# A change to a kernel

A Trainium2 kernel in raw Bass. Each change is traced through the code before it is run; then its result is given, and at the end why.

## The inputs

From the reference program:

~~~python
D_MODEL = 1024
BATCH = 1
SEQ = 512
DEPTH = 1
CHUNK = 64
Q_BLOCK = 128
SB_HEADS = 8
SB_HEAD_DIM = 64
SB_WIDTH = SB_HEADS * SB_HEAD_DIM
GLA_HEADS = 4
GLA_KEY_WIDTH = D_MODEL // 2
GLA_VALUE_WIDTH = D_MODEL
GLA_DK = GLA_KEY_WIDTH // GLA_HEADS
GLA_DV = GLA_VALUE_WIDTH // GLA_HEADS
GLA_GATE_RANK = 16
GLA_GATE_TAU = 16.0
D_FF = 4 * D_MODEL
EPS = 1e-6
SPLIT_SIZES = (SB_WIDTH, SB_WIDTH, SB_WIDTH,
               GLA_KEY_WIDTH, GLA_KEY_WIDTH, GLA_VALUE_WIDTH, GLA_VALUE_WIDTH, GLA_GATE_RANK,
               D_MODEL, D_MODEL)
D_IN = 3 * SB_WIDTH + 2 * GLA_KEY_WIDTH + 2 * GLA_VALUE_WIDTH + GLA_GATE_RANK + 2 * D_MODEL
DEPTH_2 = 2
N_MIXERS = 2
HEAD_DIM = 64
V_DIM = 2 * HEAD_DIM
N_HEADS = D_MODEL // V_DIM
QK_WIDTH = N_HEADS * 2 * HEAD_DIM
V_WIDTH = N_HEADS * V_DIM
ROT_DIM = HEAD_DIM // 4
ROPE_THETA = 500000.0
CONV_WIDTH = 3
CONV_DIM = D_MODEL
D_FF_2 = 4 * D_MODEL
N_ATTN = (DEPTH_2 + 1) // 2
N_CONV = DEPTH_2 // 2
def setup_inputs(seed=0):
    out = dict(first_inputs(seed))
    for name, value in second_inputs(seed + 1).items():
        if name != "x":
            out[name + "_2"] = value
    return out
def setup_inputs(seed=0):
    import zlib
    import numpy as np
    out = dict(_drawn_inputs(seed))
    spreads = {}
    factors = {'norm_mix': 2.86,
     'b_gate_up': 3.639,
     'gla_norm': 21.0,
     'norm_mlp': 25.29,
     'attn_lambda_q2_2': 8.0,
     'attn_lambda_k2_2': 7.622,
     'attn_subln_g_2': 11.337,
     'norm_mlp_pre_2': 2.909,
     'norm_mlp_post_2': 3.159,
     'attn_lambda_q1_2': 64.0,
     'attn_lambda_k1_2': 8.0,
     'norm_mixer_post_2': 2.866}
    for name, (base, spread) in spreads.items():
        noise = np.random.default_rng([zlib.crc32(name.encode()), seed]).standard_normal(out[name].shape)
        drawn = base * np.exp(spread * noise) if base else spread * noise
        out[name] = __import__('jax').numpy.asarray(drawn.astype(out[name].dtype))
    for name, factor in factors.items():
        out[name] = (out[name] * factor).astype(out[name].dtype)
    return out
~~~

## The kernel

This version passes the check below. Parts that the changes do not touch are left out, as marked.

~~~python
from contextlib import ExitStack
import numpy as np
import concourse.bass as bass
from concourse import mybir
F32 = mybir.dt.float32
F32R = mybir.dt.float32r
BF16 = mybir.dt.bfloat16
U8 = mybir.dt.uint8
ALU = mybir.AluOpType
ACT = mybir.ActivationFunctionType
AX = mybir.AxisListType
P = 128
SEQ = 512
D = 1024
TT = SEQ // P
# ... lines 16 to 20 left out
SB_HEADS, SB_DIM = 8, 64
# ... lines 22 to 45 left out
class Phase:
    def __init__(self, name, blocks, quads=2, woven=False):
        self.name, self.blocks, self.quads, self.woven = name, blocks, quads, woven
        self.q = self.b = 0
WOVEN = ("g_qk", "g_v", "gate_sb", "proj_sb", "g_out", "gate_gla")
MLPS = ("mlp0", "mlp1", "mlp2")
def plan():
    names = [Phase("sb_qk", 2), Phase("sb_v", 1), Phase("g_qk", 2, 2, True), Phase("g_v", 2, 2, True),
             Phase("gate_sb", 2, 2, True), Phase("proj_sb", 2, 1, True), Phase("g_out", 2, 2, True),
             Phase("gate_gla", 2, 2, True), Phase("proj_gla", 2),
# ... lines 56 to 58 left out
    for ph in names:
        ph.q, ph.b = q, b
        if ph.name in MLPS:
# ... lines 62 to 69 left out
        elif not ph.woven:
# ... lines 71 to 96 left out
def build(nc, w, out):
    ph, n_quads, n_blocks = plan()
    ctx = ExitStack()
    with ctx:
# ... lines 101 to 110 left out
        a_hi = sb("a_hi", [P, KT, SEQ], F32R)
# ... lines 112 to 137 left out
        ps = ctx.enter_context(nc.psum_tensor("ps", [P, 8, 512], F32))
# ... lines 139 to 168 left out
        sb_own = [t % 2 == 1 or t == 0 for t in range(SB_HEADS)]
# ... lines 170 to 174 left out
        sbv_hi = arena_r[:, 0:2048].rearrange("p (a b) -> p a b", a=TT)
        sbv_lo = arena_r[:, 2048:4096].rearrange("p (a b) -> p a b", a=TT)
        o_sb = tmp4
        o_hi, o_lo = sbv_hi, sbv_lo
# ... lines 179 to 240 left out
        quad_done = sem("quad_done")
        turned = sem("turned")
# ... lines 243 to 249 left out
        banks_free = sem("banks_free")
# ... lines 251 to 264 left out
        qkv_hi, osb_hi, osb_lo = sem("qkv_hi"), sem("osb_hi"), sem("osb_lo")
        sb_pv, osb_out = sem("sb_pv"), sem("osb_out")
# ... lines 267 to 302 left out
        bank_done, bank_free, u_out, u_read, silu_done = sem("bank_done"), sem("bank_free"), sem("u_out"), sem("u_read"), sem("silu_done")
# ... lines 304 to 368 left out
        woven = [(name, blk) for name in WOVEN for blk in range(ph[name].blocks)]
        woven_quads = [(g, qi) for g, (name, blk) in enumerate(woven) for qi in range(ph[name].quads)]
        first_woven = ph[WOVEN[0]].q
        def bank_made(eng, g, j):
            name, blk = woven[g]
# ... lines 374 to 377 left out
        def group_moved(eng, g):
            if g == len(woven) - 1:
                eng.wait_ge(banks_free, ph["proj_gla"].b)
            else:
                eng.wait_ge(bank_free, 4 * (g + 1))
# ... lines 383 to 404 left out
        def quad_at(p, blk, qi):
            return p.q + blk * p.quads + qi
# ... lines 407 to 421 left out
        def _(sp):
# ... lines 423 to 426 left out
            def load_quad(p, blk, u, qi, src):
                load_raw(quad_at(p, blk, qi), src(blk, qi))
# ... lines 429 to 472 left out
            stream("sb_v", cols(w_in, C_SBV))
# ... lines 474 to 479 left out
            stream("proj_gla", cols(w["w_proj_gla"][0]))
# ... lines 481 to 509 left out
        def _(pool):
# ... lines 511 to 570 left out
            def level_diff(n):
                h = 1 << n
                pool.wait_ge(sb_pv, 6 if n == 0 else SB_HEADS)
# ... lines 574 to 582 left out
            for t in range(SB_HEADS - 1):
# ... lines 584 to 586 left out
            sb_after(SB_HEADS - 1)
# ... lines 588 to 646 left out
        def _(pe):
            mm = nc.tensor.matmul
            def gemm(name, operand, token_major, waits=None, ordered=None, begun=False):
                p = ph[name]
                hi, lo = operand
                def one(blk, u):
# ... lines 653 to 658 left out
                    if not (isinstance(blk_no, int) and blk_no < 2):
                        pe.wait_ge(banks_free, blk_no - 1)
                    for qi in range(p.quads):
                        n, s = quad_at(p, blk, qi), slot_of(p, u, qi)
# ... lines 663 to 671 left out
            def ordered_block(p, blk, u, hi, lo, name, n=None):
                bank0 = 4 * ((p.b + u) % 2)
                n = quad_at(p, blk, 0) if n is None else n
                pe.wait_ge(banks_free, p.b + blk - 1)
# ... lines 676 to 729 left out
            def half_pass(s, qi, bank0, half, x, js=range(4)):
                left, right = ((w_hi, a_hi), (w_hi, a_lo), (w_lo, a_hi))[x]
                ts_ = slice(SEQ // 2 * half, SEQ // 2 * (half + 1))
                for j in js:
                    for a in range(QUAD):
                        last = mm(ps[:, bank0 + j, ts_], left[:, s, a, P * j:P * (j + 1)], right[:, QUAD * qi + a, ts_],
                                  start=(half == 0 and qi == 0 and a == 0 and x == 0), stop=False, skip_group_check=True)
                return last
# ... lines 738 to 775 left out
            def begin(name, p, early=False):
                bank0 = 4 * (p.b % 2)
                s0, s1 = slot_of(p, 0, 0), slot_of(p, 0, 1)
                pe.wait_ge(hi_ready, p.q + 1)
                pe.wait_ge(turned_hi, turn_base[name] + 3)
                half_pass(s0, 0, bank0, 0, 0, (0, 1))
                pe.wait_ge(turned_lo, turn_base[name] + 4)
                half_pass(s0, 0, bank0, 0, 0, (2, 3))
                half_pass(s0, 0, bank0, 0, 1)
                pe.wait_ge(lo_ready, p.q + 1)
                half_pass(s0, 0, bank0, 0, 2)
                pe.wait_ge(hi_ready, p.q + 2)
                half_pass(s1, 1, bank0, 0, 0)
                half_pass(s1, 1, bank0, 0, 1)
                pe.wait_ge(banks_free, after_block[name])
# ... lines 791 to 794 left out
                half_pass(s1, 1, bank0, 0, 2)
# ... lines 796 to 798 left out
                half_pass(s0, 0, bank0, 1, 0)
                pe.wait_ge(turned_lo, turn_base[name] + 8)
                half_pass(s0, 0, bank0, 1, 1)
                half_pass(s0, 0, bank0, 1, 2).then_inc(quad_done, 1)
                for x in range(3):
                    last = half_pass(s1, 1, bank0, 1, x)
                last.then_inc(quad_done, 1)
            def begin_unscaled(name, p, js, others):
                bank0 = 4 * (p.b % 2)
                s0, s1 = slot_of(p, 0, 0), slot_of(p, 0, 1)
                pe.wait_ge(hi_ready, p.q + 1)
                pe.wait_ge(turned_hi, turn_base[name] + 3)
                half_pass(s0, 0, bank0, 0, 0, js)
                pe.wait_ge(turned_lo, turn_base[name] + 4)
                half_pass(s0, 0, bank0, 0, 0, others)
                half_pass(s0, 0, bank0, 0, 1)
                pe.wait_ge(lo_ready, p.q + 1)
                half_pass(s0, 0, bank0, 0, 2)
                pe.wait_ge(hi_ready, p.q + 2)
                half_pass(s1, 1, bank0, 0, 0)
                pe.wait_ge(banks_free, after_block[name])
                turn_tile(name, 2)
                half_pass(s1, 1, bank0, 0, 1)
                pe.wait_ge(lo_ready, p.q + 2)
                half_pass(s1, 1, bank0, 0, 2, (0, 1))
                turn_tile(name, 3)
                half_pass(s1, 1, bank0, 0, 2, (2, 3))
                pe.wait_ge(turned_hi, turn_base[name] + 7)
                half_pass(s0, 0, bank0, 1, 0)
                pe.wait_ge(turned_lo, turn_base[name] + 8)
                half_pass(s0, 0, bank0, 1, 1)
                half_pass(s0, 0, bank0, 1, 2).then_inc(quad_done, 1)
                for x in range(3):
                    last = half_pass(s1, 1, bank0, 1, x)
# ... lines 833 to 855 left out
            def up_quad(name, r, k):
                p, n = ph[name], item(name, r, f"u{k}")
                bank0 = 4 * ((p.b + k // 2) % 2)
                if k % 2 == 0:
                    if r:
                        pe.wait_ge(y_added, ADDS * (FAST * MLPS.index(name) + r) - (0 if k else 2))
                    else:
                        pe.wait_ge(banks_free, p.b)
# ... lines 864 to 895 left out
            def mlp(name, following, chunks):
# ... lines 897 to 902 left out
                pe.wait_ge(banks_free, p.b + 1)
# ... lines 904 to 916 left out
            p = ph["sb_v"]
            for qi in range(2):
                pe.wait_ge(a_ready, QUAD * (qi + 1))
                pe.wait_ge(lo_ready, p.q + qi + 1)
                if qi == 0:
                    pe.wait_ge(banks_free, p.b - 1)
                multiply(hi=a_hi, lo=a_lo, s=slot_of(p, 0, qi), qi=qi, bank0=4 * (p.b % 2), quads=2,
                         token_major=True).then_inc(quad_done, 1)
                if qi == 0:
                    pe.wait_ge(banks_free, p.b)
# ... lines 927 to 929 left out
            def woven_piece(m, j):
                n = first_woven + m
                g, qi = woven_quads[m]
                name, blk = woven[g]
# ... lines 934 to 937 left out
                if qi == 0:
                    if g == 0:
                        pe.wait_ge(banks_free, ph["sb_v"].b + 1)
                    else:
                        pe.wait_ge(bank_free, 4 * (g - 1) + j + 1)
# ... lines 943 to 958 left out
            def feed(k):
                for c in range(fed[0], fed[0] + k):
                    woven_piece(c // 4, c % 4)
                fed[0] += k
            pe.wait_ge(banks_free, ph["sb_v"].b)
# ... lines 964 to 988 left out
            def sb_values(t):
                pe.wait_ge(sbw_lo, t + 1)
                if t:
                    pe.wait_ge(osb_out, t)
# ... lines 993 to 995 left out
                for j in range(TT):
                    ws = slice(COL[j], COL[j] + SEQ - P * j)
                    for x, (v_, w_) in enumerate(((sbv_hi, sb_whi), (sbv_hi, sb_wlo[t]), (sbv_lo, sb_whi))):
# ... lines 999 to 1005 left out
                        last = mm(ps[:, SIDE], low_w[:, k], right[:, k], start=(k == 0 and x == 0), stop=(k == KT - 1 and x == 1))
                last.then_inc(low_mm, 1)
            def gate_up(h):
                if h:
                    pe.wait_ge(u_out, h)
                else:
                    pe.wait_ge(low_out, 2)
                    pe.wait_ge(low_rest, 1)
                    pe.wait_ge(up_lo, 1)
                mm(ps[:, SIDE], up_w[:, GLA_DK * h:GLA_DK * (h + 1)], low_t, start=True, stop=True).then_inc(up_mm, 1)
            sb_scores(0)
            pe.wait_ge(gains_out, 1)
            gate_low()
            for h in range(GLA_HEADS):
                feed(1)
                gate_up(h)
            for t in range(SB_HEADS):
                if t:
                    feed(4)
                sb_sums(t)
                feed(1)
                if t < SB_HEADS - 1:
                    sb_scores(t + 1)
                feed(1)
                sb_values(t)
            def level(n):
                if n:
                    pe.wait_ge(g_fac, n)
# ... lines 1034 to 1042 stand in the diff
            def state_parts(c, col):
                for h in range(GLA_HEADS):
                    m = 3 * h + c
                    last = mm(psf[:, col + GLA_DV * h:col + GLA_DV * (h + 1)], g_kt[:, P * m:P * (m + 1)],
                              x_tm[:, c, GLA_DV * h:GLA_DV * (h + 1)], start=True, stop=True)
                return last
            def gla_out(c):
                pe.wait_ge(st_ready, min(c + 2, 3))
                if c >= 2:
                    pe.wait_ge(go_out, c - 1)
                for h in range(GLA_HEADS):
                    dst = ps[:, 6 - 2 * (c % 2) + h // 2, GLA_DV * (h % 2):GLA_DV * (h % 2 + 1)]
                    col = SEQ * h + P * c
                    last = mm(dst, g_at[:, col:col + P], x_tm[:, c, GLA_DV * h:GLA_DV * (h + 1)], start=True, stop=(c == 0))
                    if c:
                        last = mm(dst, g_q[:, col:col + P], g_state[c - 1][:, GLA_DV * h:GLA_DV * (h + 1)], start=False, stop=True)
                last.then_inc(go_mm, 1)
            def gla_turn(i):
                pe.wait_ge(gout_ready, i + 1)
                if i < 2:
                    pe.wait_ge(go_out, i + 3)
                else:
                    pe.wait_ge(turned_lo, turn_base["o_gla"] + 2 * (i - 2) + 2)
                for half in range(2):
                    for a in range(4):
                        k = 4 * half + a
                        last = nc.tensor.transpose(ps[:, 6 - 2 * (i % 2) + half, P * a:P * (a + 1)], silu[:, i, P * k:P * (k + 1)], ident)
                    last.then_inc(turned, 1)
            for n in range(LEVELS):
                level(n)
                feed(4)
            level(LEVELS)
            feed(2)
            pe.wait_ge(kd_ready, 1)
            pe.wait_ge(g_sel, LEVELS + 1)
            for m in range(12):
                col = SEQ * (m // 3) + P * (m % 3)
                last = nc.tensor.transpose(psf[:, 2048 + P * m:2048 + P * (m + 1)], g_k[:, col:col + P], ident)
            last.then_inc(kd_turned, 1)
            feed(2)
            pe.wait_ge(kd_out, 1)
            state_parts(0, 2048)
            state_parts(1, 3072).then_inc(st_mm, 1)
            feed(2)
            pe.wait_ge(st_ready, 1)
            state_parts(2, 2048).then_inc(st_mm, 1)
            feed(1)
            gla_out(0)
            gla_out(1)
# ... lines 1092 to 1106 stand in the diff
            gla_turn(3)
            pe.wait_ge(lo_ready, p.q + 1)
            half_pass(s0, 0, bank0, 0, 2)
            pe.wait_ge(turned_hi, turn_base["o_gla"] + 8)
            half_pass(s0, 0, bank0, 1, 0)
            pe.wait_ge(turned_lo, turn_base["o_gla"] + 8)
            half_pass(s0, 0, bank0, 1, 1)
            half_pass(s0, 0, bank0, 1, 2).then_inc(quad_done, 1)
            pe.wait_ge(lo_ready, p.q + 2)
            multiply(a_hi, a_lo, slot_of(p, 0, 1), 1, bank0, 2, False, True).then_inc(quad_done, 1)
            gemm("proj_gla", A, False, begun=True)
            gemm("w_out", H, True, lambda blk, qi: [(chunk_lo, 2 * qi + 2)], "h_mlp0")
            begin("h_mlp0", ph["mlp0"], True)
            mlp("mlp0", "h_mix1", 4)
            pair_w = [[z_[:, u].rearrange("p a n -> p (a n)").rearrange("p (k n) -> p k n", k=KT) for z_ in (w_hi, w_lo)]
                      for u in range(2)]
            def pair_pass(z_, half, x, fs=range(2)):
                ts_ = slice(SEQ // 2 * half, SEQ // 2 * (half + 1))
                wh, wl = pair_w[(first_pair + z_) % 2]
                left, right = ((wh, a_hi), (wh, a_lo), (wl, a_hi))[x]
                for f in fs:
                    for k in range(KT):
                        last = mm(ps[:, 2 * z_ + f, ts_], left[:, k, P * f:P * (f + 1)], right[:, k, ts_],
                                  start=(half == 0 and k == 0 and x == 0), stop=True, skip_group_check=True)
                return last
            assert after_block["h_mix1"] % 2 == 0
            pe.wait_ge(hi_ready, first_pair + 1)
            pe.wait_ge(turned_hi, turn_base["h_mix1"] + 4)
# ... lines 1135 to 1142 left out
            pe.wait_ge(banks_free, after_block["h_mix1"])
# ... lines 1144 to 1194 left out
            def part_piece(blk, j):
# ... lines 1196 to 1201 left out
                else:
                    pe.wait_ge(banks_free, ph["qkv"].b + blk)
# ... lines 1204 to 1306 left out
            pe.wait_ge(banks_free, p.b)
# ... lines 1308 to 1337 left out
            pe.wait_ge(banks_free, p.b + 1)
# ... lines 1339 to 1346 left out
        def _(act):
            step = Steps(act, act_step)
            def split_quad(n):
# ... lines 1350 to 1354 left out
                nc.scalar.activation(w_hi[:, n % 2], raw_at[raw_slot[n]], ACT.Copy).then_inc(hi_ready, 1)
            def split(p, blk, u, qi):
                if quad_at(p, blk, qi) + 2 < n_quads:
                    split_quad(quad_at(p, blk, qi) + 2)
            def body(p, blk, u, evac=None):
                for qi in range(p.quads):
                    split(p, blk, u, qi)
                if evac:
                    act.wait_ge(quad_done, quad_at(p, blk, p.quads))
                    evac(blk, 4 * ((p.b + u) % 2))
            def phase(name, evac=None):
                p = ph[name]
                if p.blocks % 2:
                    return body(p, 0, 0, evac)
                for blk in pairs(act, p):
                    for u in range(2):
                        body(p, blk + u, u, evac)
# ... lines 1372 to 1379 left out
            def round_chunk(n, src, dst):
                act.wait_ge(chunk_f32, n)
                nc.scalar.activation(dst, src, ACT.Copy).then_inc(chunk_hi, 1)
# ... lines 1383 to 1392 left out
            def operand(src, op, ready=None, used=None):
# ... lines 1394 to 1397 left out
                nc.scalar.activation(op_hi[op], quarter[src], ACT.Copy).then_inc(chunk_hi, 1)
# ... lines 1399 to 1451 left out
            def high(name, i):
                for half in range(2):
                    act.wait_ge(turned, turn_base[name] + 2 * i + half + 1)
                    nc.scalar.activation(a_hi[:, 4 * half:4 * half + 4, P * i:P * (i + 1)],
                                         ps[:, tile_bank(name, i, half)].rearrange("p (a b) -> p a b", a=4),
                                         ACT.Copy).then_inc(turned_hi, 1)
            def begin_h():
# ... lines 1459 to 1462 left out
                for k in range(KT):
                    s_, a = slot_of(p, 0, k // QUAD), k % QUAD
                    act.wait_ge(x_in[k], 16)
                    nc.scalar.activation(h_hi[:, k], y_fm[:, k], ACT.Copy, scale=mix_col[:, k:k + 1]).then_inc(x_hi, 1)
                    act.wait_ge(raw_full[s_] if a == QUAD - 1 else first_w[k], 16)
                    nc.scalar.activation(w_hi[:, s_, a], w_raw[:, s_, a], ACT.Copy).then_inc(
# ... lines 1469 to 1472 left out
            def rest_h():
                p = ph["sb_qk"]
                def qk_high(blk):
                    act.wait_ge(banks_free, p.b + blk + 1)
                    nc.scalar.activation(qk_r[:, blk:16:4], qk_full[:, blk], ACT.Copy,
                                         scale=1.0 if blk else SB_DIM ** -0.5).then_inc(qkv_hi, 1)
                split(p, 0, 0, 0)
# ... lines 1480 to 1482 left out
                split(p, 0, 0, 1)
                qk_high(0)
                for k in range(KT):
                    act.wait_ge(a_full, k + 1)
                    nc.scalar.activation(a_hi[:, k], y_fm[:, k], ACT.Copy).then_inc(a_high, 1)
                split(p, 1, 1, 0)
                split(p, 1, 1, 1)
                qk_high(1)
            def junction(name, mid_split, last_split, early_split=lambda: None):
                tile0, kind, add, adds, turn_, _ = junctions[name]
                def moved(i):
                    if i < TT - 1:
                        act.wait_ge(tile_out, tile0 + i + 1)
                    else:
                        act.wait_ge(banks_free, after_block[name])
# ... lines 1498 to 1537 left out
                    added(3)
                high(name, 2)
                high(name, 3)
            def guess(n, v, dst0, dst, made, sm):
                act.wait_ge(*made)
                step(nc.scalar.activation(dst0, v, ACT.Ln))
                nc.scalar.activation(dst, dst0, ACT.Exp, scale=-0.5).then_inc(sm, 1)
            def held_split(name, qi):
                n = last_q(name) + 2 if name in MLPS else quad_at(ph[name], ph[name].blocks - 1, 0)
                return lambda: split_quad(n + 2 + qi)
            def turned_out(name, gain, dst):
                for k in range(turns[name]):
                    act.wait_ge(turned, turn_base[name] + k + 1)
                    src = ps[:, turn_bank(name, k)]
                    g = gain(k)
                    if g is None:
                        last = nc.scalar.activation(dst[:, k], src, ACT.Copy)
                    else:
                        last = nc.scalar.activation(dst[:, k], src, ACT.Copy, scale=g)
                    last.then_inc(turned_hi, 1)
            act.dma_start(mix_col, w["norm_mix_columns"]).then_inc(mix_col_in, 16)
            act.dma_start(consts[:, K_ID:K_ID + P], w["shape_consts"][:, K_ID:K_ID + P]).then_inc(ident_in, 16)
            nc.scalar.preload_act_table_set("natural_log_exp_and_others")
            begin_h()
            rest_h()
            act.wait_ge(low_in, 16)
            act.wait_ge(low_clear, 1)
            nc.scalar.activation(low_w[:, :, 0:GLA_RANK], low_raw[:, :, 0:GLA_RANK], ACT.Copy).then_inc(low_split_hi, 1)
# ... lines 1566 to 1572 stand in the diff
                if t and sb_own[t] == sb_own[t - 1]:
                    act.wait_ge(sb_pv, t)
                elif t:
                    act.wait_ge(sb_pv, t - 1)
                d = sb_t[t]
                step(nc.scalar.activation(d, z, ACT.Abs))
                step(nc.scalar.activation(d, d, ACT.Exp, scale=-1.0))
                nc.scalar.activation(d, d, ACT.Ln, bias=1.0).then_inc(soft_log, 1)
            def sb_weights(t):
                act.wait_ge(c_ready, t + 1)
                nc.scalar.activation(sb_w[t], z, ACT.Exp)
                nc.scalar.activation(sb_whi, z, ACT.Exp).then_inc(w_exp, 1)
            def sb_round(t):
                act.wait_ge(sp_summed, t + 1)
                act.wait_ge(sp_after, t + 1)
                if t:
                    act.wait_ge(sb_pv, t)
                nc.scalar.activation(sb_hi, sb_sp[t], ACT.Copy).then_inc(sp_hi, 1)
            def gate_chain(d, made):
                step(nc.scalar.activation(d, d, ACT.Exp, scale=-1.0))
                step(nc.scalar.activation(d, d, ACT.Ln, bias=1.0))
                nc.scalar.activation(d, d, ACT.Exp, scale=-1.0).then_inc(made, 1)
            def gate_tiles(tiles, g):
                group_moved(act, g)
                gate_chain(fm_block(tiles, woven[g][1]), gates_made)
            def silu_gate(blk):
                act.wait_ge(clamped, blk + 1)
                gate_chain(tmp, gates_made)
# ... lines 1601 to 1605 left out
            nc.scalar.activation(low_t[0:64], ps[0:64, SIDE], ACT.Copy).then_inc(low_out, 1)
            act.wait_ge(low_out, 1)
            nc.scalar.activation(low_t[96:P], low_t[0:32].bitcast(F32), ACT.Copy).then_inc(low_out, 1)
# ... lines 1609 to 1614 left out
            for t in range(SB_HEADS):
                n = 6 + 3 * (t // 2)
                sb_weights(t)
                if t == SB_HEADS - 1:
# ... lines 1619 to 1633 left out
                if t == SB_HEADS - 2:
                    gate_tiles(gates_sb, 4)
            level_exp(0)
            act.wait_ge(osb_out, SB_HEADS)
            for k in range(TT):
                nc.scalar.activation(o_hi[:, k], o_sb[:, k], ACT.Copy).then_inc(osb_hi, 1)
# ... lines 1640 to 1653 left out
            silu_gate(1)
            level_exp(LEVELS)
            level_exp(LEVELS + 1)
            nc.scalar.activation(elast, b_cum.rearrange("p (m n) -> p m n", n=P)[:, :, P - 1], ACT.Exp,
                                 scale=1.0 / GLA_TAU).then_inc(g_exp, 1)
            split_quad(26)
            split_quad(27)
            def gla_squares(c):
                act.wait_ge(go_out, c + 1)
                if c:
                    act.wait_ge(gss_ready, c)
                else:
                    act.wait_ge(silu_done, 2)
                for h in range(GLA_HEADS):
                    last = nc.scalar.activation(tmp[:, GLA_DV * (4 * (c % 2) + h):GLA_DV * (4 * (c % 2) + h + 1)],
                                                g_o[c][:, GLA_DV * h:GLA_DV * (h + 1)], ACT.Square, scale=GLA_DV ** -0.5,
                                                accum_out=gss[:, 4 * c + h:4 * c + h + 1])
                last.then_inc(gss_ready, 1)
            def gla_high(i):
                for half in range(2):
                    act.wait_ge(turned, turn_base["o_gla"] + 2 * i + half + 1)
                    src = ps[:, 6 - 2 * (i % 2) + half].rearrange("p (a b) -> p a b", a=4)
                    for n in range(2):
                        last = nc.scalar.activation(a_hi[:, 4 * half + n:4 * half + 4:2, P * i:P * (i + 1)], src[:, n:4:2],
                                                    ACT.Copy, scale=gains[:, G_GLA + n:G_GLA + n + 1])
                    last.then_inc(turned_hi, 1)
            gla_squares(0)
            gla_squares(1)
            split_quad(28)
            gla_squares(2)
            gla_squares(3)
            gla_high(0)
            split_quad(29)
            gla_high(2)
            gla_high(3)
            gate_tiles(gates_gla, 10)
            gate_tiles(gates_gla, 11)
            def mix_hi(blk, bank0):
                for c in range(2):
                    round_chunk(2 * blk + c + 1, tmp4[:, 2 * c:2 * c + 2], h_hi[:, bass.ds(4 * blk + 2 * c, 2)])
            phase("proj_gla", mix_hi)
            body(ph["w_out"], 0, 0)
            junction("h_mlp0", held_split("w_out", 0), held_split("w_out", 1))
            mlp("mlp0", 4, 4)
            junction("h_mix1", held_split("mlp0", 0), held_split("mlp0", 1))
            def pair_raw_out(p, z_, f):
                act.wait_ge(quad_done if f else pair_bank, first_pair + 3 * p + z_ + 1 if f else 3 * p + z_ + 1)
                if p >= 2 and f == 0 and z_ == 0:
                    act.wait_ge(s_mm, 4 * p - 4)
                nc.scalar.activation(pair_raw[p % 2][:, 2 * z_ + f], ps[:, 2 + f if (p, z_) == (0, 1) else f], ACT.Copy,
                                     scale=1.0 if z_ else DIFF_DIM ** -0.5).then_inc(raw_out, 1)
            def pair_round(p, z_):
                act.wait_ge(rope_done, 2 * p + z_ + 1)
                nc.scalar.activation(pair_hi[p % 2][:, 2 * z_:2 * z_ + 2], pair_raw[p % 2][:, 2 * z_:2 * z_ + 2],
                                     ACT.Copy).then_inc(qk_hi, 1)
            def pair_v_hi(p, b):
                act.wait_ge(quad_done if b else pair_bank, first_pair + 3 * p + 3 if b else 3 * p + 3)
                if p >= 2 and b == 0:
                    act.wait_ge(o_mm, 2 * p - 2)
                nc.scalar.activation(pair_v[p % 2][0][:, 2 * b:2 * b + 2], ps[:, b].rearrange("p (i n) -> p i n", i=2),
                                     ACT.Copy).then_inc(v_hi, 1)
            def diff_exp(t):
# ... lines 1716 to 1722 left out
            def diff_round(t):
                act.wait_ge(p_turned, t + 1)
                nc.scalar.activation(pt_f, psf[:, DIFF_TURN:DIFF_TURN + TRI], ACT.Copy).then_inc(pt_hi, 1)
# ... lines 1726 to 1728 left out
            def o_copy(t):
                act.wait_ge(o_mm, t + 1)
                nc.scalar.activation(o_tm[t], ps[:, DIFF_OUT], ACT.Copy).then_inc(o_copied, 1)
# ... lines 1732 to 1736 left out
            def o_high(t, bank):
                act.wait_ge(o_turned, t + 1)
                nc.scalar.activation(ot_hi[t], ps[:, bank], ACT.Copy, scale=gains[:, N_GAINS:N_GAINS + 1]).then_inc(ot_high, 1)
            def part_move(blk, j):
# ... lines 1741 to 1744 left out
                nc.scalar.activation(y_tm[:, j, NBLK * blk:NBLK * (blk + 1)], ps[:, j % 2],
                                     ACT.Copy).then_inc(part_out if j < TT - 1 else banks_free, 1)
# ... lines 1747 to 1819 left out
            junction("h_mlp1", lambda: None, held_split("w_o", 0), lambda: split(ph["w_o"], 0, 0, 0))
            mlp("mlp1", 4 + MLP_CHUNKS, 4 + MLP_F32)
            junction("h_conv", held_split("mlp1", 0), held_split("mlp1", 1))
            def conv_hi(blk, bank0):
                if blk in (2, 3):
                    act.wait_ge(banks_free, p.b + blk + 1)
                    for a in range(4):
                        k = 4 * (blk - 2) + a
                        nc.scalar.activation(qk[:, 8 + k], y_fm[:, k], ACT.Copy, scale=convw[:, 2, k:k + 1]).then_inc(last_tap, 1)
# ... lines 1829 to 1840 left out
        def _(dve):
# ... lines 1842 to 1846 left out
            def split(p, blk, u, qi):
                if quad_at(p, blk, qi) + 2 < n_quads:
                    split_quad(quad_at(p, blk, qi) + 2)
            def body(p, blk, u, evac):
                for qi in range(p.quads):
                    split(p, blk, u, qi)
                dve.wait_ge(quad_done, quad_at(p, blk, p.quads))
                evac(blk, 4 * ((p.b + u) % 2))
            def phase(name, evac):
                p = ph[name]
                if p.blocks % 2:
                    return body(p, 0, 0, evac)
                for blk in pairs(dve, p):
                    for u in range(2):
                        body(p, blk + u, u, evac)
            def to_tiles(first, scale=None):
                def evac(blk, bank0):
                    dst = qk[:, bass.ds(first + 4 * blk, 4)]
                    src = ps[:, bank0:bank0 + 4]
                    if scale is None or blk:
                        nc.vector.tensor_copy(dst, src).then_inc(banks_free, 1)
                    else:
                        ts(dst, src, scale, None, ALU.mult).then_inc(banks_free, 1)
                return evac
            def to_tokens(dst):
                def evac(blk, bank0):
                    nc.vector.tensor_copy(tok_block(dst, blk), ps[:, bank0:bank0 + 4]).then_inc(banks_free, 1)
                return evac
            def add_tokens(dst):
                def evac(blk, bank0):
                    d = tok_block(dst, blk)
                    tt(d, ps[:, bank0:bank0 + 4], d, ALU.add).then_inc(banks_free, 1)
# ... lines 1879 to 1966 left out
            def mlp(name, chunks, f32, acc):
# ... lines 1968 to 1971 left out
                for u in range(3):
# ... lines 1973 to 1977 left out
                    if u == 2:
# ... lines 1979 to 1981 left out
                        tt(d, ps[:, bank0:bank0 + 4], d, ALU.add).then_inc(banks_free, 1)
# ... lines 1983 to 1987 left out
                    for c in range(2):
# ... lines 1989 to 1992 left out
                        if c == 0:
                            dve.wait_ge(chunk_f32, f + g + 2)
                            nc.vector.memset(small[:, 252:253], 0.0).then_inc(banks_free, 1)
# ... lines 1996 to 2031 left out
            def rest_h():
                p = ph["sb_qk"]
                each_token = mean_sum.rearrange("p (a b) -> p a b", a=1).to_broadcast([P, 4, SEQ])
                def qk_scaled(blk):
                    dve.wait_ge(quad_done, quad_at(p, blk, 2))
                    bank0 = 4 * ((p.b + blk) % 2)
                    tt(qk_full[:, blk], ps[:, bank0:bank0 + 4], each_token, ALU.mult).then_inc(banks_free, 1)
                def qk_low(blk):
                    dve.wait_ge(qkv_hi, blk + 1)
# ... lines 2041 to 2045 left out
                split(p, 0, 0, 0)
# ... lines 2047 to 2054 left out
                split(p, 0, 0, 1)
# ... lines 2056 to 2060 left out
                split(p, 1, 1, 0)
                for k in range(QUAD, KT):
                    a_low(k)
                split(p, 1, 1, 1)
                qk_scaled(1)
                qk_low(1)
            def junction(name, move, rows, mid_split, last_split, early=lambda: None):
                tile0, kind, add, adds, turn_, _ = junctions[name]
                def moved(i):
# ... lines 2070 to 2073 left out
                    move(i).then_inc(tile_out if i < TT - 1 else banks_free, 1)
                first_y = {"h_mlp1": 0, "h_conv": 4, "h_mlp2": 8, "out": 12}.get(name)
                def gained(i):
                    if i == 0:
                        dve.wait_ge(grow_in, 16 * rows)
                    dve.wait_ge(*((tile_out, tile0 + i + 1) if i < TT - 1 else (banks_free, after_block[name])))
# ... lines 2080 to 2170 left out
            def held_split(name, qi):
                n = last_q(name) + 2 if name in MLPS else quad_at(ph[name], ph[name].blocks - 1, 0)
# ... lines 2173 to 2182 left out
                    src = ps[:, turn_bank(name, k)]
                    g = gain(k)
                    if g is None:
                        last = tt(lo[:, k], src, hi[:, k].bitcast(F32), ALU.subtract)
                    else:
                        last = stt(lo[:, k], src, g, hi[:, k].bitcast(F32), ALU.mult, ALU.subtract)
                    last.then_inc(turned_lo, 1)
            begin_h()
            rest_h()
            def sbv_lo_part(blk, bank0):
                dve.wait_ge(qkv_hi, 3)
                tt(sbv_lo, ps[:, bank0:bank0 + 4], sbv_hi.bitcast(F32), ALU.subtract).then_inc(banks_free, 1)
            dve.wait_ge(consts_in, 48)
            dve.wait_ge(ident_in, 16)
            nc.vector.tensor_copy(ntri[:], consts[:, K_NTRI:K_NTRI + P]).then_inc(consts_r, 1)
            nc.vector.tensor_copy(nones[:], consts[:, K_NONE:K_NONE + P]).then_inc(consts_r, 1)
            nc.vector.tensor_copy(ident_b[:], ident).then_inc(consts_r, 1)
            nc.vector.tensor_copy(causal_b[:], tmp[:, 0:P]).then_inc(consts_r, 1)
            ts(strict_b[:], strict, 1.0, 1e30, ALU.subtract, ALU.mult).then_inc(consts_r, 1)
            step(nc.vector.tensor_copy(masks[:].rearrange("p a b -> p (a b)"), masks_f))
            dve.wait_ge(low_split_hi, 1)
            tt(low_w[:, :, 32:32 + GLA_RANK], low_raw[:, :, 0:GLA_RANK], low_w[:, :, 0:GLA_RANK].bitcast(F32),
               ALU.subtract).then_inc(low_split, 1)
            dve.wait_ge(up_hi, 1)
            tt(up_w[96:P], up_f[96:P], up_w[96:P].bitcast(F32), ALU.subtract).then_inc(up_lo, 1)
            p = ph["sb_v"]
            split(p, 0, 0, 0)
            dve.wait_ge(gains_turned, 1)
# ... lines 2211 to 2219 stand in the diff
                stt(sb_sp[t][:, 0:TRI], z, 0.0, sb_t[t], ALU.max, ALU.add).then_inc(sp_made, 1)
                dve.wait_ge(sp_made, t + 1)
                tile = lambda c: sb_sp[t][:, c:c + P]
                step(tt(tile(AFTER[1] + P), tile(COL[2] + P), tile(COL[3]), ALU.add))
                tt(tile(AFTER[0] + 2 * P), tile(COL[1] + 2 * P), tile(AFTER[1] + P), ALU.add).then_inc(sp_summed, 1)
            def sb_softplus_lo(t):
                dve.wait_ge(sp_hi, t + 1)
                tt(sb_lo[t], sb_sp[t], sb_hi.bitcast(F32), ALU.subtract).then_inc(sp_lo, 1)
            def sb_weights_lo(t):
                dve.wait_ge(w_exp, t + 1)
                tt(sb_wlo[t], sb_w[t], sb_whi.bitcast(F32), ALU.subtract).then_inc(sbw_lo, 1)
            def sb_out(t):
                dve.wait_ge(sb_pv, t + 1)
                rows = slice(SB_DIM * (t % 2), SB_DIM * (t % 2) + SB_DIM)
                nc.vector.tensor_copy(o_sb[rows, t // 2], ps[rows, SIDE]).then_inc(osb_out, 1)
            def move(g, j):
                name, blk = woven[g]
                bank_made(dve, g, j)
                src = ps[:, j]
                if name == "g_qk":
                    dst = (g_k if blk else g_q)[:, SEQ * j:SEQ * (j + 1)]
                    ins = nc.vector.tensor_copy(dst, src) if blk else ts(dst, src, GLA_DK ** -0.5, None, ALU.mult)
                elif name == "g_v":
                    ins = nc.vector.tensor_copy(x_tm[:, j, NBLK * blk:NBLK * (blk + 1)], src)
                elif name == "g_out":
                    ins = nc.vector.tensor_copy(silu[:, j, NBLK * blk:NBLK * (blk + 1)], src)
                elif name == "proj_sb":
                    dve.wait_ge(gates_made, blk + 1)
                    d = fm_block(gates_sb, blk)[:, j]
                    ins = tt(d, src, d, ALU.mult)
                else:
                    tiles = gates_sb if name == "gate_sb" else gates_gla
                    ins = ts(fm_block(tiles, blk)[:, j], src, GATE_MIN, None, ALU.max)
                ins.then_inc(banks_free if (g, j) == (len(woven) - 1, 3) else bank_free, 1)
            def gate_sum():
                dve.wait_ge(gate_log, 1)
                step(stt(u_gate, u_gate, 0.0, u_abs, ALU.min, ALU.subtract))
            def gate_keep():
                step(nc.vector.memset(keep, 1.0))
                step(nc.vector.memset(keep.rearrange("p (m n) -> p m n", n=P)[:, :, 0:1], 0.0))
# ... lines 2260 to 2268 stand in the diff
                sb_weights_lo(t)
                split_quad(n + 2)
                if t == 0:
                    move(g, 0)
                    move(g, 1)
                sb_softplus(t + 1)
                sb_out(t)
                if t:
                    move(g, 0)
                    move(g, 1)
                sb_softplus_lo(t + 1)
                move(g, 2)
                move(g, 3)
                split_quad(n + 3)
                sb_weights_lo(t + 1)
                sb_softplus(t + 2)
                sb_out(t + 1)
                move(g + 1, 0)
                split_quad(n + 4)
                sb_softplus_lo(t + 2)
                move(g + 1, 1)
                move(g + 1, 2)
                if t == 0:
                    gate_sum()
                    gate_keep()
                move(g + 1, 3)
                sb_weights_lo(t + 2)
                split_quad(n + 5)
                sb_softplus(t + 3)
# ... lines 2298 to 2301 left out
                else:
                    dve.wait_ge(sb_pv, SB_HEADS - 1)
# ... lines 2304 to 2309 left out
                if t + 4 < SB_HEADS:
                    sb_softplus(t + 4)
# ... lines 2312 to 2332 left out
            def silu_clamp(blk):
                dve.wait_ge(bank_free, 4 * (woven.index(("g_out", blk)) + 1))
# ... lines 2335 to 2412 left out
                    last = stt(d, g_o[c][:, GLA_DV * h:GLA_DV * (h + 1)], grstd[:, 4 * c + h:4 * c + h + 1], d, ALU.mult, ALU.mult)
                last.then_inc(gout_ready, 1)
            def gla_high(i):
                for half in range(2):
                    dve.wait_ge(turned, turn_base["o_gla"] + 2 * i + half + 1)
                    src = ps[:, 6 - 2 * (i % 2) + half].rearrange("p (a b) -> p a b", a=4)
                    for n in range(2):
                        last = ts(a_hi[:, 4 * half + n:4 * half + 4:2, P * i:P * (i + 1)], src[:, n:4:2],
                                  gains[:, G_GLA + n:G_GLA + n + 1], None, ALU.mult)
                    last.then_inc(turned_hi, 1)
            def gla_low(i):
                for half in range(2):
                    dve.wait_ge(turned_hi, turn_base["o_gla"] + max(4, 2 * i + half + 1))
                    src = ps[:, 6 - 2 * (i % 2) + half].rearrange("p (a b) -> p a b", a=4)
                    for n in range(2):
                        cs = (slice(None), slice(4 * half + n, 4 * half + 4, 2), slice(P * i, P * (i + 1)))
                        last = stt(a_lo[cs], src[:, n:4:2], gains[:, G_GLA + n:G_GLA + n + 1], a_hi[cs].bitcast(F32),
                                   ALU.mult, ALU.subtract)
                    last.then_inc(turned_lo, 1)
            gla_move(0)
            gla_move(1)
            gla_norm(0)
            split_quad(28)
            gla_move(2)
            gla_norm(1)
            gla_move(3)
            gla_norm(2)
            move(11, 0)
# ... lines 2441 to 2448 stand in the diff
            gla_low(2)
            gla_low(3)
            def mix_gla(blk, bank0, between=lambda: None):
                dve.wait_ge(gates_made, 4 + blk + 1)
                for c in range(2):
                    f = tmp4[:, 2 * c:2 * c + 2]
                    last = tt(f, ps[:, bank0 + 2 * c:bank0 + 2 * c + 2], fm_tiles(gates_gla, blk, c), ALU.mult)
                    if c:
                        last.then_inc(banks_free, 1)
                step(nc.vector.memset(small[:, 255:256], 0.0))
                for c in range(2):
                    f = tmp4[:, 2 * c:2 * c + 2]
                    tt(f, f, fm_tiles(gates_sb, blk, c), ALU.add).then_inc(chunk_f32, 1)
                between()
                for c in range(2):
                    ks = slice(4 * blk + 2 * c, 4 * blk + 2 * c + 2)
                    lo_chunk(2 * blk + c + 1, tmp4[:, 2 * c:2 * c + 2], h_hi[:, ks], h_lo[:, ks])
                dve.wait_ge(chunk_lo, 2 * blk + 2)
            p = ph["proj_gla"]
            split(p, 0, 0, 0)
            split(p, 0, 0, 1)
            dve.wait_ge(quad_done, quad_at(p, 0, 2))
            mix_gla(0, 4 * (p.b % 2))
            split(p, 1, 1, 0)
            dve.wait_ge(quad_done, quad_at(p, 1, 2))
            mix_gla(1, 4 * ((p.b + 1) % 2), lambda: split(p, 1, 1, 1))
            dve.wait_ge(x_again, 16)
            body(ph["w_out"], 0, 0, add_tokens(x_tm))
# ... lines 2477 to 2610 left out
            dve.wait_ge(banks_free, ph["w_o"].b)
# ... lines 2612 to 2615 left out
            def add_first():
                dve.wait_ge(quad_done, ph["w_o"].q + 1)
                d = y_tm[:, 2:4, 0:NBLK]
                tt(d, ps[:, 2:4], d, ALU.add).then_inc(banks_free, 1)
            junction("h_mlp1", add_parts, 5, lambda: split(ph["w_o"], 0, 0, 0), held_split("w_o", 0), add_first)
# ... lines 2621 to 2629 left out
            def gate_c(blk):
                dve.wait_ge(quad_done, quad_at(p, blk, 2))
                bank0 = 4 * ((p.b + blk) % 2)
                tt(qk[:, 4 * blk:4 * blk + 4], ps[:, bank0:bank0 + 4], each_token, ALU.mult).then_inc(banks_free, 1)
            dve.wait_ge(var_made, 1)
            nc.vector.reciprocal(inv_var, var[1]).then_inc(inv_made, 1)
            split(p, 0, 0, 0)
            split(p, 0, 0, 1)
            split(p, 1, 1, 0)
            dve.wait_ge(scale_in, 16)
            gate_c(0)
            split(p, 1, 1, 1)
            gate_c(1)
            for blk in range(2, p.blocks):
                for qi in range(2):
                    split(p, blk, blk % 2, qi)
                dve.wait_ge(quad_done, quad_at(p, blk, 2))
# ... lines 2647 to 2649 left out
                if blk < 4:
                    dve.wait_ge(banks_free, p.b + blk - 1)
                    tt(y_fm[:, g:g + 4], src, qk[:, g:g + 4], ALU.mult).then_inc(banks_free, 1)
                    dve.wait_ge(banks_free, p.b + blk + 1)
                    for a in range(4):
                        conv(g + a)
                else:
                    for a in range(4):
                        tt(qk[:, g + a], ps[:, bank0 + a], qk[:, 8 + g + a], ALU.mult).then_inc(chunk_f32, 1)
                    nc.vector.memset(small[:, 244 + blk:245 + blk], 0.0).then_inc(banks_free, 1)
# ... lines 2660 to 2686 left out
~~~

## The check

Each version is built for the chip and then run in the instruction-level simulator with its race detector on. The run must end, and the outputs must be finite and agree with the reference within bounds. A version can fail by a data race, a semaphore race, a deadlock, NaN or inf, wrong values, a read of memory that it has not written, or a refusal by the build. The simulator fills memory that was never written with NaN and refuses most reads of bytes that still belong to an earlier tile.

## Change 1, to the kernel above

~~~diff
--- before.py
+++ after.py
@@ -1034,9 +1034,10 @@
                     pe.wait_ge(g_sel, n)
                 else:
                     pe.wait_ge(w_exp, SB_HEADS)
-                    pe.wait_ge(osb_out, SB_HEADS)
                 left, right = (g_k, g_q) if n == 0 else (g_f[(n - 1) % 4], g_f[(n - 1) % 4])
                 for m in range(16):
+                    if n == 0 and m == 12:
+                        pe.wait_ge(osb_out, SB_HEADS)
                     ms = slice(P * m, P * (m + 1))
                     last = mm(psf[:, 2048 + P * m:2048 + P * (m + 1)], left[:, ms], right[:, ms], start=True, stop=True)
                 last.then_inc(g_mm, 1)
@@ -1092,15 +1093,18 @@
             feed(1)
             gla_out(2)
             gla_out(3)
-            feed(4)
+            feed(3)
             p = ph["proj_gla"]
             s0, bank0 = slot_of(p, 0, 0), 4 * (p.b % 2)
             gla_turn(0)
             gla_turn(1)
-            pe.wait_ge(banks_free, p.b)
+            feed(1)
+            pe.wait_ge(bank_free, 4 * len(woven) - 1)
             pe.wait_ge(hi_ready, p.q + 1)
             pe.wait_ge(turned_hi, turn_base["o_gla"] + 4)
-            half_pass(s0, 0, bank0, 0, 0)
+            half_pass(s0, 0, bank0, 0, 0, (0, 1, 2))
+            pe.wait_ge(banks_free, p.b)
+            half_pass(s0, 0, bank0, 0, 0, (3,))
             gla_turn(2)
             pe.wait_ge(turned_lo, turn_base["o_gla"] + 4)
             half_pass(s0, 0, bank0, 0, 1)
@@ -1566,7 +1570,11 @@
             act.wait_ge(up_in, 64)
             nc.scalar.activation(up_w, up_f, ACT.Copy).then_inc(up_hi, 1)
             act.wait_ge(low_split, 1)
-            phase("sb_v", lambda blk, bank0: nc.scalar.activation(sbv_hi, ps[:, bank0:bank0 + 4], ACT.Copy).then_inc(qkv_hi, 1))
+            p = ph["sb_v"]
+            split(p, 0, 0, 0)
+            act.wait_ge(quad_done, quad_at(p, 0, 2))
+            nc.scalar.activation(sbv_hi, ps[:, 4 * (p.b % 2):4 * (p.b % 2) + 4], ACT.Copy).then_inc(qkv_hi, 1)
+            split(p, 0, 0, 1)
             z = psf[:, SB_Z:SB_Z + TRI]
             def sb_soft(t):
                 act.wait_ge(z_ready, t + 1)
@@ -2211,9 +2219,9 @@
             nc.vector.tensor_copy(gains[:, 0:N_GAINS], ps[:, SIDE, 0:N_GAINS]).then_inc(gains_out, 1)
             dve.wait_ge(gains_out, 1)
             step(ts(gains[:, N_GAINS:N_GAINS + 1], gains[:, G_SUBLN:G_SUBLN + 1], 1.0 - LAMBDA_INIT, None, ALU.mult))
-            split(p, 0, 0, 1)
             dve.wait_ge(quad_done, quad_at(p, 0, 2))
             sbv_lo_part(0, 4 * (p.b % 2))
+            split(p, 0, 0, 1)
             z = psf[:, SB_Z:SB_Z + TRI]
             def sb_softplus(t):
                 dve.wait_ge(soft_log, t + 1)
@@ -2260,9 +2268,9 @@
             def gate_scan():
                 nc.vector.tensor_tensor_scan(b_cum, keep, u_gate, 0.0, ALU.mult, ALU.add).then_inc(b_ready, 1)
                 dve.wait_ge(b_ready, 1)
-            sb_softplus(0)
             dve.wait_ge(low_out, 1)
             tt(low_t[64:96], ps[0:32, SIDE], low_t[0:32].bitcast(F32), ALU.subtract).then_inc(low_rest, 1)
+            sb_softplus(0)
             sb_softplus_lo(0)
             for t in range(0, SB_HEADS, 4):
                 n, g = 6 + 3 * (t // 2), 3 * t // 4
@@ -2441,8 +2449,8 @@
             gla_norm(3)
             move(11, 1)
             move(11, 2)
+            gla_high(1)
             move(11, 3)
-            gla_high(1)
             gla_low(0)
             gla_low(1)
             split_quad(29)
~~~

### Trace

1. The hunks, in order.
   - PE `level`: the wait `osb_out >= SB_HEADS` moves from before all 16 matmuls to before m = 12 at n = 0 (PSUM banks 4 to 7).
   - PE tail: `feed(4)` becomes `feed(3)`, then `gla_turn(0)`, `gla_turn(1)`, `feed(1)`. A new wait `bank_free >= 4 * len(woven) - 1` precedes `half_pass` for j = 0, 1, 2, and `banks_free >= p.b` now precedes j = 3 only.
   - ACT `sb_v`: `phase` is unrolled, and the second `split` goes after the evacuation into `sbv_hi`.
   - DVE `sb_v`: `split(p, 0, 0, 1)` goes after `sbv_lo_part`.
   - DVE: `sb_softplus(0)` goes after the `low_t[64:96]` subtraction.
   - DVE tail: `gla_high(1)` goes before `move(11, 3)`.

2. Hunk 1. Columns 2048 + 128m put m = 0..3 in bank 4, 4..7 in 5, 8..11 in 6 and 12..15 in 7. Could banks 4 to 6 still be read? The readers of `z` are `sb_softplus` on DVE and the Exp passes on ACT. `w_exp` reaches 8 on the second Exp of t = 7, which follows the other on a FIFO queue. DVE's `sb_softplus(7)` precedes it through the score chain. `sb_out` reads `ps[rows, SIDE]`; the value of SIDE is left out, and m = 12 fits bank 7.

3. The old wait also brought the DVE writes of `g_q` and `g_k` along. Are they still ordered? Pieces fed so far are 4 + 8·2 + 7·4 = 48, or 12 quads, which are the quads of g = 0..5. For g = 5, qi = 0, PE itself waited `bank_free >= 4 * (g - 1) + j + 1`, at least 17. Both g_qk groups account for the first 8 increments, so the operands are written.

4. Hunk 2, the count. Woven quads are 4 + 4 + 4 + 2 + 4 + 4 = 22, hence 88 pieces. Before the tail come 48, then 4·LEVELS, then 2 + 2 + 2 + 1 + 1 + 4 = 12. With LEVELS = 7 the sum is 88. So `feed(3)` ends at c = 86, and the moved `feed(1)` is c = 87: m = 21, j = 3, group 11 (`gate_gla`, block 1), qi = 1.

5. Is the number 47 right? `move` increments `bank_free` for every (g, j) except (11, 3), which goes to `banks_free`. Twelve groups give 47, so 47 means that `move(11, 2)` is complete and banks 0 to 2 are read. `sb_qk` has b = 0, `sb_v` b = 2, and the woven groups count as one, so `proj_gla` has b = 4 and `bank0` = 0. The early passes write banks 0, 1, 2; bank 3 waits for `move(11, 3)`. The PSUM handover is closed.

6. Can the new order deadlock? `gla_turn(1)` needs `gout_ready >= 2` and `go_out >= 4`, which come from `gla_norm(1)` and `gla_move(3)`, both ahead of `move(11, 0)` on DVE. `split_quad(28)` shares slot 0 with quad 26 (m = 20, c = 80..83), fed already. `split_quad(29)` shares slot 1 with quad 27, which ends at c = 87; on ACT it follows `gla_high(0)` and on DVE it follows `gla_low(1)`, so neither holds back the turns. DVE's `gla_high(1)` needs `turned` from `gla_turn(1)`, which PE issues before c = 87. No cycle shows.

7. What do the turns release? `gla_high(0)` on ACT waits only for `turned >= base + 1` and `base + 2`, then writes `a_hi[:, 4 * half + n:4 * half + 4:2, 0:128]`. `gla_high(1)` on DVE waits for base + 3 and base + 4 and writes columns 128 to 255. Formerly all 88 pieces preceded the first transpose on PE, and matmuls complete in program order, so `turned` also said that the pieces were finished. Now piece 87 comes after both turns, and `turned` says nothing about it.

8. Does piece 87 read `a_hi`? The operand lines of `woven_piece` are left out, so the printed lines must decide. The evacuation of `gate_gla` is `ts(..., src, GATE_MIN, None, ALU.max)`, with no per-token factor, whereas `qk_scaled`, fed by the unnormalised `h_hi`, multiplies by `each_token`. The gate's operand must therefore be the normalised activations. The printed code puts those in `a_hi[:, k]` in `rest_h`, guarded by `a_full`, and `sb_v` multiplies with `a_hi, a_lo`. No other printed buffer holds them. With qi = 1 the piece reads k = 4..7 over tokens in 0..511.

9. Could a line still order the writes after piece 87? ACT reaches `gla_high(0)` after `gla_squares(3)`; its waits there are `go_out`, `gss_ready`, `silu_done` and the slot for quad 28. None needs quad 27. Half 1 (k = 4..7) is released by the second `turned` increment of `gla_turn(0)`, while PE has all of `gla_turn(1)` still to do before c = 87. On DVE, `gla_high(1)` now stands ahead of `move(11, 3)`, whose `bank_made` was what would have waited for the last piece. It follows only `move(11, 2)`, which is about bank 2.

10. So PE reads `a_hi[:, 4:8]` while ACT and DVE write columns 0..255 of the same rows, with no wait between them. The Trainium skill's architecture page says that engines run in parallel and order only through semaphores. `a_lo` is safe: `gla_low(0)` comes after `move(11, 3)` on DVE.

11. Hunks 3 and 4. ACT waits `quad_done >= 6` for quads 4 and 5, split earlier. Quad 6's split still precedes, quad 7's now follows; `hi_ready` keeps its order. DVE's low split of quad 7 follows `sbv_lo_part`, whose `qkv_hi >= 3` ACT raises before its own split 7. The first consumer of quad 7 is c = 4, later on PE. Closed.

12. Hunk 5. `low_out` comes from ACT's copy of `ps[0:64, SIDE]` after `gate_low`, whose printed waits do not include the softplus results. The subtraction gives `low_rest`, which `gate_up(0)` needs. Some ACT lines nearby are left out, but no cycle shows in the printed ones.

13. Weighing. The unordered overwrite of `a_hi` by ACT and DVE against the last gate piece does not hang on timing: the release is issued before the read. Wrong gate values for tokens 0..255 would follow, but a race detector meets the conflict first. The residual doubt is the unprinted operand of `woven_piece`. The forecast is a data race.

Verdict before the run: it fails with a data race (chance of passing: 10 in 100).

### Result

The version failed with a data race.

~~~text
RaceCondition: Single-core race (core 0)
WRITE(a_hi) without proper synchronization with prior op READ(a_hi) which is PE instruction #1883, but this WRITE is only synchronized with PE instructions through #1872.
Prior Instruction I-2795 :  PE Matmult out=[dt.float32@ps_set+1536:[[4096, 128], [1, 512]]] in=[dt.float32r@a_hi_set+2048:[[4096, 128], [1, 512]], dt.float32r@w_lo_set+2432:[[4096, 128], [1, 128]]] start_tensor_calc=False stop_tensor_calc=False tile_size=(128, 128) tile_position=(0, 0) 
Current Instruction I-11200 : ACT Activation wait:S[turned]>=2 out=[dt.float32r@a_hi_set+2048:[[4096, 128], [1024, 2], [1, 128]]] in=[dt.float32@ps_set+3584:[[4096, 128], [256, 2], [1, 128]], 0, dt.float32@gains_set:[[32, 128], [1, 1]], 0] func=ActivationFunctionType.Copy 
~~~

## Trying a fix

Steps 7 to 10 found it: WRITE(a_hi) I-11200, ACT's `gla_high(0)` at `turned` 2, is ordered only through PE #1872, while piece 87's READ is #1883 (I-2795, bank 3, k = 4). ACT and DVE's `gla_high(1)` both need quad 27's completion; the early turns can stay.

~~~diff
--- before.py
+++ after.py
@@ -1691,4 +1691,5 @@
             gla_squares(2)
             gla_squares(3)
+            act.wait_ge(quad_done, ph["proj_gla"].q)
             gla_high(0)
             split_quad(29)
@@ -2450,4 +2451,5 @@
             move(11, 1)
             move(11, 2)
+            dve.wait_ge(quad_done, ph["proj_gla"].q)
             gla_high(1)
             move(11, 3)
~~~

`proj_gla` has q = 28, so both writers wait until quads 0 to 27 are done, and PE issues piece 87 before its next wait on either writer. No cycle shows: both initial turns need from ACT and DVE only earlier work. The left-out `woven_piece` likely attaches the 28th `quad_done` increment to its last piece, since later waits use cumulative quad numbers. A different placement, or a second race hidden by the first, is the remaining risk. Chance of passing: 86 in 100.

The patched version passed the check.

The passing run, in the simulator and not on a chip, confirms that both waits together cure the reported race and leave the turns early. It tests neither wait alone, and no message named the DVE pair. The 28th `quad_done` increment in the left-out `woven_piece` was guessed, as the forecast says. The patch gives up overlap: `gla_high` half 0 also waits, though by step 8 a qi = 1 piece reads only k = 4..7.

## Why change 1 failed

The deciding rule is in the architecture page of the Trainium skill: engines run in parallel and only a semaphore orders them, and unsynchronised access is a real hazard. Before the change, `feed(4)` stood ahead of `gla_turn(0)`, and PE matmuls complete in program order, so `turned` also proved the reads finished. A chip could therefore multiply the last gate tile by overwritten activations (not run).

The trace in hindsight. The forecast of a data race was right, and step 9 decided it. Step 8 says "No other printed buffer holds them"; `y_fm` does, as the source of the copy into `a_hi[:, k]`. The operand was inferred, since the body of `woven_piece` is left out; the message settles that it is `a_hi`, at k = 4. Step 2 lists the readers of `z` without the `ACT.Abs` pass of `sb_soft`; that pass comes before the Exp passes of the same t on ACT, so the step's conclusion about the banks does not change. Step 13 says that wrong gate values "would follow"; they could, since the values depend on which access comes first. The recount of 88 pieces holds, with LEVELS = 7 assumed in step 4. Step 9's remark on `bank_made` also rests on left-out lines. The deadlock question of step 6 is answered only by the patched version's pass in the simulator, with the two waits added. The DVE half remains unreported.

To carry over. When an instruction that reads a buffer moves behind one whose semaphore releases a writer on another engine, or the writer moves ahead of a wait, check whether that semaphore or wait was also the only proof that the read of the buffer to be overwritten had finished.
